# A change to a kernel

A Trainium2 kernel in Tile. Each change is traced through the code before it is run; then its result is given, and at the end why.

## The inputs

From the reference program:

~~~python
D_MODEL = 2048
BATCH = 1
SEQ = 512
DEPTH = 1
MEM_LEN = 256
EPS = 1e-6
NEG = -1e30
BIG = 1e30
NSA_HEADS = 8
NSA_KV_HEADS = 2
NSA_GROUP = NSA_HEADS // NSA_KV_HEADS
NSA_DK = 128
NSA_DV = 128
CMP_LEN = 32
CMP_STRIDE = 16
CMP_HIDDEN = 256
SEL_BLOCK = 64
SEL_TOP = 16
WINDOW = 512
NSA_QBLOCK = 64
GLA_HEADS = 4
GLA_DK = 128
GLA_DV = 256
GLA_GATE_RANK = 16
GLA_GATE_NORM = 16.0
GLA_CHUNK = 64
D_MIX = NSA_HEADS * NSA_DV + GLA_HEADS * GLA_DV
MEM_HEADS = 4
MEM_DH = 128
D_FF = -(-8 * D_MODEL // (3 * 256)) * 256
IN_SIZES = (
    NSA_HEADS * NSA_DK,
    NSA_KV_HEADS * NSA_DK, NSA_KV_HEADS * NSA_DV,
    NSA_KV_HEADS * NSA_DK, NSA_KV_HEADS * NSA_DV,
    NSA_KV_HEADS * NSA_DK, NSA_KV_HEADS * NSA_DV,
    3 * NSA_HEADS,
    GLA_HEADS * GLA_DK, GLA_HEADS * GLA_DK,
    GLA_HEADS * GLA_DV,
    GLA_GATE_RANK,
    GLA_HEADS * GLA_DV,
)
D_IN = sum(IN_SIZES)
kernel_name = 'hymba_nsa_gla_alibi_memory_block'
~~~

The reference program's inputs, by name, type and shape:

~~~text
x: float32 [1, 512, 2048]
mem: float32 [1, 256, 2048]
g_mix: float32 [1, 2048]
w_in: float32 [1, 2048, 5672]
b_nsa_gate: float32 [1, 24]
g_q: float32 [1, 128]
g_kc: float32 [1, 128]
g_ks: float32 [1, 128]
g_kw: float32 [1, 128]
pe_k: float32 [1, 32, 128]
pe_v: float32 [1, 32, 128]
w_ck1: float32 [1, 4096, 256]
w_ck2: float32 [1, 256, 128]
w_cv1: float32 [1, 4096, 256]
w_cv2: float32 [1, 256, 128]
g_nsa_out: float32 [1, 128]
w_gk2: float32 [1, 16, 512]
b_gk: float32 [1, 512]
g_gla_out: float32 [1, 256]
w_out: float32 [1, 2048, 2048]
g_cross: float32 [1, 2048]
g_mem: float32 [1, 2048]
w_cq: float32 [1, 2048, 512]
w_ck: float32 [1, 2048, 512]
w_cv: float32 [1, 2048, 512]
g_cq: float32 [1, 128]
g_ck: float32 [1, 128]
w_co: float32 [1, 512, 2048]
g_ffn: float32 [1, 2048]
w_gu: float32 [1, 2048, 11264]
w_down: float32 [1, 5632, 2048]
~~~

## The kernel

This version passes the check below. Lines that stand in the diff are not repeated here, as marked.

~~~python
import math
from contextlib import ExitStack
import numpy as np
import concourse.bass as bass
import concourse.tile as tile
from concourse import mybir
from concourse._compat import with_exitstack
F32 = mybir.dt.float32
F32R = mybir.dt.float32r
U32 = mybir.dt.uint32
AF = mybir.ActivationFunctionType
OP = mybir.AluOpType
AX = mybir.AxisListType
T = 512
D = 2048
KT = D // 128
MEM = 256
NT = T // 128
D_FF = 5632
NF = D_FF // 128
FCH = 11
FT = NF // FCH
# ... lines 23 to 31 stand in the diff
for _name, _w in (("g_mix", 16), ("g_cross", 16), ("g_mem", 16), ("g_ffn", 16), ("g_q", 1), ("g_kc", 1),
                  ("g_ks", 1), ("g_kw", 1), ("g_nsa", 1), ("g_gla", 2), ("b_gk", 4), ("g_cq", 1), ("g_ck", 1),
                  ("b_gate", 1), ("pe_k", 32), ("pe_v", 32), ("eps", 1), ("one", 1), ("valid", 4)):
    SV[_name] = (_n, _n + _w)
    _n += _w
NSV = _n
@with_exitstack
def hybrid_block(ctx: ExitStack, tc: tile.TileContext, x_t, mem_t, sv, cmat, mreset, umask, w_a, w_gate, w_b,
                 w_gk2, w_c1, w_c2, w_out, w_cq, w_ck, w_cv, w_co, w_gu, w_down, y_t):
# ... lines 41 to 52 stand in the diff
    def split(hi, lo, src, gain=None):
        if gain is None:
            S.copy(hi, src)
            V.tensor_sub(lo, src, hi)
        else:
            S.activation(hi, src, AF.Copy, scale=gain)
            V.scalar_tensor_tensor(lo, src, gain, hi, op0=OP.mult, op1=OP.subtract)
    def split_row(src, gain=None, tag="X"):
        pair = row(tag, F32R), row(tag, F32R)
        split(*pair, src, gain)
# ... lines 63 to 76 stand in the diff
            c = a % 1024
            return hi[:, c:c + n], lo[:, c:c + n]
    def mm3(ps, lhs, rhs, start, stop):
        mm(ps, lhs[0], rhs[0], start=start, stop=False)
        mm(ps, lhs[0], rhs[1], start=False, stop=False)
# ... lines 82 to 148 stand in the diff
    acc = [bank("mm") for _ in range(NT)]
    for kt in range(KT):
        if kt % 4 == 0:
            w = Weights(w_b[0, kt // 4], 2048)
        xr = row("U")
        nc.sync.dma_start(xr, x_t[:, kt, :])
        xt = split_row(xr, vec("g_mix", kt))
        xg.append(xt)
        if kt == 0:
            S.activation(ss, xr, AF.Square)
        else:
            sq = row("sq")
            S.activation(sq, xr, AF.Square)
            V.tensor_add(ss, ss, sq)
        for i in range(NT):
            mm3(acc[i], part(xt, 128 * i, 128), w(512 * (kt % 4), 512), start=kt == 0, stop=kt == KT - 1)
    rs = token_norm(ss, D)
    rc = token_norm_col(ss, D, NT)
# ... lines 167 to 184 stand in the diff
        return project(Weights(w_a[n], 2048), xg)
    ga = row("U")
    gates = pool.tile([128, NT, 24], F32, name="gates")
    ps = project(Weights(w_gate, 56 * KT), xg, m=56)
    V.tensor_mul(ga[:56], ps, rs[:56])
    sg = row("q1")
    V.tensor_scalar(sg[32:56], ga[32:56], vec("b_gate", p=slice(32, 56)), None, op0=OP.add)
    S.activation(sg[32:56], sg[32:56], AF.Exp, scale=-1.0)
    V.tensor_scalar(sg[32:56], sg[32:56], 1.0, None, op0=OP.add)
    V.reciprocal(sg[32:56], sg[32:56])
    pg = bank()
    for i in range(NT):
        PE.transpose(pg[:, 24 * i:24 * i + 24], sg[32:56, 128 * i:128 * i + 128], ident[32:56, 32:56])
    V.tensor_copy(gates, pg[:, :24 * NT].rearrange("p (i h) -> p i h", h=24))
    gcmp = gates.rearrange("p i (h b) -> p i h b", b=3)[:, :, :, 0]
    va = SV["valid"][0]
    V.tensor_mul(gcmp, gcmp, vecs[:, va:va + NT][:, :, None].to_broadcast([128, NT, NH]))
    mix = [None] * KT
    def gla_prepare(h):
        q, k = row("U"), row("U")
        ps = in_tile(2 * h)
        V.scalar_tensor_tensor(q, ps, HEAD_SCALE, rs, op0=OP.mult, op1=OP.mult)
        ps = in_tile(2 * h + 1)
        V.tensor_mul(k, ps, rs)
        return q, k
    def gla_head(h, q, k):
        c, u = row("U"), row("U")
        pz = bank()
        mm(pz, gk2[:, 128 * h:128 * h + 128], ga[:16], start=True, stop=True)
        b = vec("b_gk", h)
        t1 = row("sq")
        S.activation(t1, pz, AF.Abs, bias=b)
        S.activation(t1, t1, AF.Exp, scale=-1.0)
        S.activation(t1, t1, AF.Ln, bias=one)
        la = row("q1")
        V.tensor_scalar(la, pz, b, 0.0, op0=OP.add, op1=OP.min)
        V.tensor_sub(la, la, t1)
        V.tensor_tensor_scan(c, reset, la, 0.0, op0=OP.mult, op1=OP.add)
        e64 = sb([128, 8], "e64", 2)
        e128 = sb([128, 4], "e128", 2)
        c8 = c.rearrange("p (n s) -> p n s", s=64)
        V.tensor_copy(e64, c8[:, :, 63])
        V.tensor_sub(u.rearrange("p (n s) -> p n s", s=64), e64[:, :, None].to_broadcast([128, 8, 64]), c8)
        at = sb([128, 1280], "P", 2)
        G.memset(at[:, :512], 0.0)
        diag = at[:, :512].rearrange("p (j i) -> p j i", i=128)
        def place(n, ps):
            m = um[n // 4][:, 128 * (n % 4):128 * (n % 4) + 128][:, None, :].to_broadcast([128, NT, 128])
            V.copy_predicated(diag, m, ps.rearrange("p (j i) -> p j i", i=128))
        ps = bank()
        for j in range(NT):
            b = slice(128 * j, 128 * j + 128)
            mm(ps[:, b], k[:, b], q[:, b], start=True, stop=True)
        place(7, ps)
        def level(s, ex):
            def v(t):
                return t.rearrange("p (n t s) -> p n t s", t=2, s=s)
            V.tensor_mul(v(ex)[:, :, 0], v(k)[:, :, 0], v(ex)[:, :, 0])
            V.tensor_mul(v(ex)[:, :, 1], v(q)[:, :, 1], v(ex)[:, :, 1])
            return ex
        for n, s in enumerate(LEVELS):
            ex = row("e")
            e4 = ex.rearrange("p (n t s) -> p n t s", t=2, s=s)
            if s == 64:
                src = [u.rearrange("p (n t s) -> p n t s", t=2, s=s), c.rearrange("p (n t s) -> p n t s", t=2, s=s)]
                sign = 1.0
            else:
                c3 = c.rearrange("p (n s) -> p n s", s=2 * s)
                V.tensor_sub(ex.rearrange("p (n s) -> p n s", s=2 * s), c3,
                             c3[:, :, s - 1:s].to_broadcast([128, T // (2 * s), 2 * s]))
                src = [e4, e4]
                sign = -1.0
            S.activation(e4[:, :, 0], src[0][:, :, 0], AF.Exp, scale=sign / GATE_NORM)
            S.activation(e4[:, :, 1], src[1][:, :, 1], AF.Exp, scale=1.0 / GATE_NORM)
            qk = level(s, ex)
            ps = bank()
            for j in range(NT):
                b = slice(128 * j, 128 * j + 128)
                mm(ps[:, b], qk[:, b], qk[:, b], start=True, stop=True)
            place(n, ps)
        for s, e in ((128, e64), (256, e128)):
            half = s // 2
            ev = e.rearrange("p (n t) -> p n t", t=2)
            cv_ = c.rearrange("p (n t s) -> p n t s", t=2, s=half)[:, :, 1]
            uv_ = u.rearrange("p (n t s) -> p n t s", t=2, s=half)[:, :, 0]
            shp = [128, T // s, half]
            V.tensor_add(cv_, cv_, ev[:, :, 0:1].to_broadcast(shp))
            V.tensor_add(uv_, uv_, ev[:, :, 1:2].to_broadcast(shp))
            if s == 128:
                V.tensor_add(e128, ev[:, :, 0], ev[:, :, 1])
            ex = row("e")
            e4 = ex.rearrange("p (n t s) -> p n t s", t=2, s=s)
            S.activation(e4[:, :, 0], u.rearrange("p (n t s) -> p n t s", t=2, s=s)[:, :, 0], AF.Exp,
                         scale=1.0 / GATE_NORM)
            S.activation(e4[:, :, 1], c.rearrange("p (n t s) -> p n t s", t=2, s=s)[:, :, 1], AF.Exp,
                         scale=1.0 / GATE_NORM)
            qk = level(s, ex)
            ps = bank()
            if s == 128:
                mm(ps[:, 0:128], qk[:, 0:128], qk[:, 128:256], start=True, stop=True)
                mm(ps[:, 128:256], qk[:, 256:384], qk[:, 384:512], start=True, stop=True)
                V.tensor_copy(at[:, 512:640], ps[:, 0:128])
                V.tensor_copy(at[:, 1152:1280], ps[:, 128:256])
            else:
                mm(ps[:, 0:256], qk[:, 0:128], qk[:, 256:512], start=True, stop=True)
                mm(ps[:, 256:512], qk[:, 128:256], qk[:, 256:512], start=True, stop=True)
                V.tensor_copy(at[:, 640:1152], ps)
        return at
    def gla_out(h, at):
        off = (512, 896, 1152)
        os = []
        pn = None
        for m in range(2):
            o = bank()
            col = 256 * (h % 2) + 128 * m
            for j in range(NT):
                v = vl[h // 2][j][:, col:col + 128]
                mm(o[:, 128 * j:128 * j + 128], v, at[:, 128 * j:128 * j + 128], start=j == 0, stop=j in (0, 3))
                if j < 3:
# ... lines 304 to 331 stand in the diff
            p8 = vecs[:, a:a + 8][:, :, None].to_broadcast([128, 8, 31])
            for kv in range(2):
                src = us[kv].rearrange("p (n l) -> p l n", l=16)
# ... lines 335 to 343 stand in the diff
        V.tensor_scalar(h1, h1, 1.0, None, op0=OP.add)
        V.reciprocal(h1, h1)
        V.tensor_mul(h1, pre, h1)
        pt = bank()
        for m in range(2):
            PE.transpose(pt[:, 64 * m:64 * m + 64], h1[:, 128 * m:128 * m + 128], ident[:64, :64])
        ht = sb([128, 2, 64], "ht", 1)
        V.tensor_copy(ht, pt[:, :128].rearrange("p (m n) -> p m n", n=64))
        return ht
    def short_rows(n):
        us = []
        for kv in range(2):
            ps = in_tile(n + kv)
            u = row("U")
# ... lines 358 to 395 stand in the diff
        sm = sb([128, 3, NT], "sm", 2)
# ... lines 397 to 404 stand in the diff
        V.tensor_sub(pc, mn[:, 0, :][:, :, None].to_broadcast([128, NT, 32]), pc)
        S.activation(pc, pc, AF.Exp)
        V.reduce_sum(sm[:, 0, :], pc, axis=AX.X)
        ps_ = []
        for b in range(2):
            p = sb([128, 1280], "P", 2)
# ... lines 411 to 417 stand in the diff
                S.activation(pi, pi, AF.Exp, bias=mn[:, 1 + b, i:i + 1], scale=-1.0,
                             accum_out=sm[:, 1 + b, i:i + 1])
            ps_.append(p)
        cf = sb([128, 3, NT], "cf", 2)
        V.reciprocal(cf, sm)
        V.tensor_mul(cf, cf, gates[:, :, 3 * h:3 * h + 3].rearrange("p i b -> p b i"))
        V.tensor_mul(pc, pc, cf[:, 0, :][:, :, None].to_broadcast([128, NT, 32]))
# ... lines 425 to 460 stand in the diff
        nsa_head(h)
    for m in range(8):
        ps = in_tile(24 + m)
        r1, e = row("q1"), row("e")
        V.tensor_mul(r1, ps, rs)
        S.activation(e, r1, AF.Exp, scale=-1.0)
# ... lines 467 to 488 stand in the diff
            S.activation(ss, xr, AF.Square)
        else:
            sq = row("sq")
            S.activation(sq, xr, AF.Square)
            V.tensor_add(ss, ss, sq)
    mixp = [split_row(t) for t in mix]
    xs = []
    for m in range(KT):
# ... lines 497 to 504 stand in the diff
        ps = project(Weights(w_out[m], 2048), mixp)
# ... lines 506 to 527 stand in the diff
        mn = sb([128, 3, NT], "mn", 2)
        halves = []
        for a in range(2):
            s = bank()
            for i in range(2):
                mm(s[:, MEM * i:MEM * i + MEM], cq[h][:, 128 * (2 * a + i):128 * (2 * a + i) + 128], ck[h],
                   start=True, stop=True)
            p = row("e")
            V.tensor_reduce(mn[:, 0, 2 * a:2 * a + 2], s.rearrange("p (i n) -> p i n", i=2), axis=AX.X, op=OP.max,
                            negate=True)
            for i in range(2):
                j = 2 * a + i
                S.activation(p[:, MEM * i:MEM * i + MEM], s[:, MEM * i:MEM * i + MEM], AF.Exp,
                             bias=mn[:, 0, j:j + 1], scale=1.0, accum_out=sm[:, 0, j:j + 1])
            V.reciprocal(mn[:, 1, 2 * a:2 * a + 2], sm[:, 0, 2 * a:2 * a + 2])
            for i in range(2):
                j = 2 * a + i
                pi = p[:, MEM * i:MEM * i + MEM]
                V.tensor_scalar(pi, pi, mn[:, 1, j:j + 1], None, op0=OP.mult)
            halves.append(p)
        o = bank()
        for b in range(2):
            tp = bank()
            for i in range(NT):
                c = MEM * (i % 2) + 128 * b
                PE.transpose(tp[:, 128 * i:128 * i + 128], halves[i // 2][:, c:c + 128], ident)
            pt = row("U")
            (S.copy if b else V.tensor_copy)(pt, tp)
            mm(o, cv[b][:, 128 * h:128 * h + 128], pt, start=b == 0, stop=b == 1)
        oc.append(split_row(o, tag="U"))
    ss = row("ss")
    x2g = []
    for mq in range(4):
        w = Weights(w_co[mq], 2048)
        for mi in range(4):
            m = 4 * mq + mi
            ps = bank("mm")
            for h in range(4):
                mm3(ps, w(512 * h + 128 * mi, 128), oc[h], start=h == 0, stop=h == 3)
            residual(m, ps, xs[m], ss)
            x2g.append(split_row(xs[m], vec("g_ffn", m)))
    rs = token_norm(ss, D)
    def gate_up(f):
        pg = project(Weights(w_gu[2 * f], 2048), x2g)
        pu = project(Weights(w_gu[2 * f + 1], 2048), x2g)
        g1, s1 = row("q1"), row("sq")
        V.tensor_mul(g1, pg, rs)
        S.activation(s1, g1, AF.Silu)
        V.tensor_mul(s1, s1, rs)
        V.tensor_mul(g1, pu, s1)
        return split_row(g1, tag="U")
    def down(c, hs):
        for mq in range(4):
            w = Weights(w_down[c, mq], 2048)
            for mi in range(4):
                m = 4 * mq + mi
                ps = bank("mm")
                for f in range(FT):
                    mm3(ps, w(512 * mi + 128 * f, 128), hs[f], start=f == 0, stop=f == FT - 1)
                V.tensor_add(xs[m], ps, xs[m])
                if c == FCH - 1:
                    nc.sync.dma_start(y_t[m], xs[m])
    hs = []
    for f in range(NF):
        hs.append(gate_up(f))
        if f % FT == 0 and f:
            down(f // FT - 1, hs[f - FT:f])
    down(FCH - 1, hs[-FT:])
_OUT = (16, 128, 512)
def _a_tiles(w):
    k, n = w.shape
    return np.ascontiguousarray(w.reshape(k // 128, 128, n // 128, 128).transpose(2, 1, 0, 3)).reshape(
        n // 128, 128, k)
def _b_group(w):
    return np.ascontiguousarray(w.reshape(4, 4, 128, w.shape[1]).transpose(0, 2, 1, 3)).reshape(4, 128, -1)
# ... lines 603 to 619 stand in the diff
        um[:, a] = (j // (2 * s) == i // (2 * s)) & (j % (2 * s) < s) & (i % (2 * s) >= s)
    um[:, 7] = j == i
    return cm, reset, um.reshape(128, 1024)
def _pack(inputs):
    a = {k: np.asarray(v) for k, v in inputs.items()}
    f = np.float32
    w_in = a["w_in"][0]
    cols = {}
    o = 0
    for name, n in (("q", 1024), ("k_c", 256), ("v_c", 256), ("k_s", 256), ("v_s", 256), ("k_w", 256), ("v_w", 256),
                    ("g", 24), ("q_l", 512), ("k_l", 512), ("v_l", 1024), ("a_l", 16), ("r_l", 1024)):
        cols[name] = w_in[:, o:o + n]
        o += n
    tiles = []
    for h in range(GH):
        tiles += [cols["q_l"][:, 128 * h:128 * h + 128], cols["k_l"][:, 128 * h:128 * h + 128]]
    for name in ("k_c", "v_c", "k_s", "k_w", "q", "r_l"):
        tiles.append(cols[name])
    w_a = _a_tiles(np.concatenate(tiles, axis=1))
    wg = np.zeros((D, 56), f)
    wg[:, 0:16] = cols["a_l"]
    wg[:, 32:56] = cols["g"]
    w_gate = np.ascontiguousarray(wg.reshape(KT, 128, 56).transpose(1, 0, 2)).reshape(128, KT * 56)
    w_b = np.stack([_b_group(cols["v_l"][:, :512]), _b_group(cols["v_l"][:, 512:]),
                    _b_group(np.concatenate([cols["v_s"], cols["v_w"]], axis=1))])
    def col(v):
        return v.reshape(-1, 128).T
    sv = np.zeros((128, NSV), f)
    def put(name, v):
        s = SV[name]
        sv[:, s[0]:s[1]] = v
    for name in ("g_mix", "g_cross", "g_mem", "g_ffn", "g_q", "g_kc", "g_ks", "g_kw", "b_gk", "g_cq", "g_ck"):
        put(name, col(a[name][0]))
    put("g_nsa", col(a["g_nsa_out"][0]))
    put("g_gla", col(a["g_gla_out"][0]))
    sv[32:56, SV["b_gate"][0]] = a["b_nsa_gate"][0]
    put("pe_k", a["pe_k"][0].T)
    put("pe_v", a["pe_v"][0].T)
    put("eps", 1e-6)
    put("one", 1.0)
    put("valid", (np.arange(128)[:, None] + 128 * np.arange(4)[None, :] >= 31).astype(f))
    def c1(w):
        return np.ascontiguousarray(w.reshape(4, 8, 128, 256).transpose(0, 2, 1, 3)).reshape(4, 128, 2048)
    def c2(w):
        return w.reshape(2, 128, 128).transpose(1, 0, 2)
    gu = a["w_gu"][0]
    wgu = np.ascontiguousarray(gu.reshape(KT, 128, 2, NF, 128).transpose(3, 2, 1, 0, 4)).reshape(2 * NF, 128, 2048)
    dn = a["w_down"][0]
    wdn = np.ascontiguousarray(dn.reshape(FCH, FT, 128, 4, 4, 128).transpose(0, 3, 2, 4, 1, 5)).reshape(
        FCH, 4, 128, 2048)
    co = np.ascontiguousarray(a["w_co"][0].reshape(4, 128, 4, 512).transpose(2, 1, 0, 3)).reshape(4, 128, 2048)
    cm, reset, um = _constants()
    return {
        "x_t": np.ascontiguousarray(a["x"][0].T.reshape(KT, 128, T).transpose(1, 0, 2)),
        "mem_t": np.ascontiguousarray(a["mem"][0].T.reshape(KT, 128, MEM).transpose(1, 0, 2)).reshape(128, KT * MEM),
        "sv": sv, "cmat": cm, "mreset": reset, "umask": um, "w_a": w_a, "w_gate": w_gate, "w_b": w_b,
        "w_gk2": np.ascontiguousarray(a["w_gk2"][0]),
        "w_c1": np.stack([c1(a["w_ck1"][0]), c1(a["w_cv1"][0])]),
        "w_c2": np.ascontiguousarray(np.stack([c2(a["w_ck2"][0]), c2(a["w_cv2"][0])], axis=1)),
        "w_out": _a_tiles(a["w_out"][0]), "w_cq": _a_tiles(a["w_cq"][0]), "w_ck": _a_tiles(a["w_ck"][0]),
        "w_cv": _b_group(a["w_cv"][0]), "w_co": co, "w_gu": wgu, "w_down": wdn,
    }
def kernel(**inputs):
    import concourse.bacc as bacc
    from concourse.bass_utils import run_bass_kernel_spmd
    arrays = _pack(inputs)
    nc = bacc.Bacc("TRN2", target_bir_lowering=False, num_devices=1)
    args = [nc.dram_tensor(k, v.shape, mybir.dt.from_np(v.dtype), kind="ExternalInput").ap()
            for k, v in arrays.items()]
    args.append(nc.dram_tensor("out_0_dram", _OUT, F32, kind="ExternalOutput").ap())
    with tile.TileContext(nc) as tc:
        hybrid_block(tc, *args)
    r = run_bass_kernel_spmd(nc, [arrays], core_ids=[0])
    y = r.results[0]["out_0_dram"].reshape(D, T)
    return np.ascontiguousarray(y.T).reshape(1, T, D)
~~~

## The check

Each version is built for the chip and then run in the instruction-level simulator with its race detector on. The run must end, and the outputs must be finite and agree with the reference within bounds. A version can fail by a data race, a semaphore race, a deadlock, NaN or inf, wrong values, a read of memory that it has not written, or a refusal by the build. The simulator fills memory that was never written with NaN and refuses most reads of bytes that still belong to an earlier tile. Tile gives a tile its slot at its first write; tiles of one tag take their slots in the order in which the code first writes them, while other ready work may be reordered; a deadlock over slots is found when the kernel is built.

## Change 1, to the kernel above

~~~diff
--- before.py
+++ after.py
@@ -23,9 +23,11 @@
 NH = 8
 GH = 4
 GATE_NORM = 16.0
+EPS = 1e-6
 HEAD_SCALE = 128.0 ** -0.5
 LEVELS = (64, 32, 16, 8, 4, 2, 1)
 POFF = (0, 128, 384, 768)
+PTB = 1
 TOFF = (0, 512, 896, 1152)
 SV = {}
 _n = 0
@@ -41,12 +43,13 @@
     nc = tc.nc
     V, S, G, PE = nc.vector, nc.scalar, nc.gpsimd, nc.tensor
     pool = ctx.enter_context(tc.tile_pool(name="sb", bufs=1))
+    dram = ctx.enter_context(tc.tile_pool(name="dram", bufs=12, space=bass.MemoryType.DRAM))
     psp = ctx.enter_context(tc.tile_pool(name="ps", bufs=1, space=bass.MemoryType.PSUM))
     def sb(shape, tag, bufs, dt=F32):
         return pool.tile(shape, dt, name=tag, tag=tag, bufs=bufs)
     def bank(tag="at"):
         return psp.tile([128, 512], F32, name=tag, tag=tag, bufs=4)
-    BUFS = {"X": 32, "U": 26, "e": 2, "q1": 2, "sq": 2, "rs": 2, "nb": 1, "ss": 1}
+    BUFS = {"X": 32, "U": 25, "e": 2, "q1": 2, "sq": 3, "sh": 1, "sl": 1, "rs": 2, "nb": 1, "ss": 1}
     def row(tag, dt=F32):
         return sb([128, 512], tag, BUFS[tag], dt)
     mm = PE.matmul
@@ -63,14 +66,14 @@
         return pair
     class Weights:
         def __init__(self, src, cols):
-            raw = sb([128, 2048], "w", 2)
-            nc.sync.dma_start(raw[:, :cols], src)
             self.parts = []
             with tc.high_priority(offset=400):
                 for a in range(0, cols, 1024):
                     b = min(a + 1024, cols)
+                    raw = sb([128, 1024], "w", 3)
+                    nc.sync.dma_start(raw[:, :b - a], src[:, a:b])
                     hi, lo = sb([128, 1024], "wh", 3, F32R), sb([128, 1024], "wl", 3, F32R)
-                    split(hi[:, :b - a], lo[:, :b - a], raw[:, a:b])
+                    split(hi[:, :b - a], lo[:, :b - a], raw[:, :b - a])
                     self.parts.append((hi, lo))
         def __call__(self, a, n):
             hi, lo = self.parts[a // 1024]
@@ -82,67 +85,122 @@
         mm(ps, lhs[1], rhs[0], start=False, stop=stop)
     def part(pair, a, n):
         return pair[0][:, a:a + n], pair[1][:, a:a + n]
-    def weights(src, cols):
-        w = sb([128, 2048], "w", 2)[:, :cols]
-        nc.sync.dma_start(w, src)
-        return w
     vecs = pool.tile([128, NSV], F32, name="vecs")
-    cm = pool.tile([128, 896], F32, name="cm")
+    cm = pool.tile([128, 768], F32, name="cm")
     um = [row("U").bitcast(U32) for _ in range(2)]
     gk2 = row("U")[:16]
     reset = row("U")
-    c2 = pool.tile([128, 2, 2, 128], F32, name="c2")
     S.dma_start(vecs, sv)
     S.dma_start(cm, cmat)
     for i in range(2):
         S.dma_start(um[i], umask[:, 512 * i:512 * i + 512])
     S.dma_start(reset, mreset)
     S.dma_start(gk2, w_gk2)
-    S.dma_start(c2, w_c2)
     S.preload_act_table_set("natural_log_exp_and_others")
-    ident, ones = cm[:, 0:128], cm[:, 128:256]
-    dist, cdist = cm[:, 256:768], cm[:, 768:896]
+    ident = cm[:, 0:128]
+    ones_r = pool.tile([128, 128], F32R, name="ones_r")
+    dist, cdist = cm[:, 128:640], cm[:, 640:768]
     def vec(name, i=0, p=slice(0, 128)):
         a = SV[name][0] + i
         return vecs[p, a:a + 1]
     eps, one = vec("eps"), vec("one")
+    S.activation(ones_r, ident, AF.Copy, bias=1.0, scale=0.0)
     gains = pool.tile([128, 2], F32, name="gains")
     V.tensor_scalar(gains[:, 0:1], vec("g_q"), -HEAD_SCALE, None, op0=OP.mult)
     V.tensor_scalar(gains[:, 1:2], vec("g_cq"), HEAD_SCALE, None, op0=OP.mult)
     g_q, g_cq = gains[:, 0:1], gains[:, 1:2]
-    def inv_rms(dst, src, n, p=slice(0, 128)):
-        S.activation(dst, src, AF.Ln, bias=eps[p], scale=1.0 / n)
+    def inv_rms(dst, src, n, tmp):
+        S.activation(dst, src, AF.Ln, bias=eps, scale=1.0 / n)
         S.activation(dst, dst, AF.Exp, scale=-0.5)
+        S.activation(tmp, dst, AF.Square)
+        V.scalar_tensor_tensor(tmp, src, n * EPS, tmp, op0=OP.add, op1=OP.mult)
+        V.tensor_scalar(tmp, tmp, -0.5 / n, 1.5, op0=OP.mult, op1=OP.add)
+        V.tensor_mul(dst, dst, tmp)
+    def column_sums(sq, cols=T):
+        hi, lo = row("sh", F32R)[:, :cols], row("sl", F32R)[:, :cols]
+        split(hi, lo, sq)
+        ps = bank()[:, :cols]
+        mm(ps, ones_r, hi, start=True, stop=False)
+        mm(ps, ones_r, lo, start=False, stop=True)
+        return ps
     def token_norm(ss, n, cols=T):
-        ps = bank()
-        mm(ps[:, :cols], ones, ss, start=True, stop=True)
         rs = row("rs")[:, :cols]
-        inv_rms(rs, ps[:, :cols], n)
+        inv_rms(rs, column_sums(ss, cols), n, row("sq")[:, :cols])
         return rs
     def token_norm_col(ss, n, tiles):
         ps = bank()
         for i in range(tiles):
-            mm(ps[:, i:i + 1], ss[:, 128 * i:128 * i + 128], ones[:, 0:1], start=True, stop=True)
+            mm(ps[:, i:i + 1], ss[:, 128 * i:128 * i + 128], one, start=True, stop=True)
         rc = sb([128, 4], "rc", 2)[:, :tiles]
-        inv_rms(rc, ps[:, :tiles], n)
+        inv_rms(rc, ps[:, :tiles], n, sb([128, 4], "rt", 1)[:, :tiles])
         return rc
     def head_norm(ps, rs, gain, dst, cols=T):
         q1 = row("q1")[:, :cols]
         V.tensor_mul(q1, ps, rs)
         sq = row("sq")[:, :cols]
         S.activation(sq, q1, AF.Square)
-        pn = bank()[:, :cols]
-        mm(pn, ones, sq, start=True, stop=True)
-        r = row("sq")[:, :cols]
-        inv_rms(r, pn, 128)
-        V.scalar_tensor_tensor(dst, q1, gain, r, op0=OP.mult, op1=OP.mult)
+        pn = column_sums(sq, cols)
+        r, t = row("sq")[:, :cols], row("sq")[:, :cols]
+        inv_rms(r, pn, 128, t)
+        if isinstance(dst, tuple):
+            V.scalar_tensor_tensor(t, q1, gain, r, op0=OP.mult, op1=OP.mult)
+            split(*dst, t)
+        else:
+            V.scalar_tensor_tensor(dst, q1, gain, r, op0=OP.mult, op1=OP.mult)
     def project(w, src, cols=T, m=128):
         ps = bank("mm")
         for kt in range(len(src)):
-            f = mm3 if isinstance(w, Weights) else mm
-            lhs = w(m * kt, m) if isinstance(w, Weights) else w[:, m * kt:m * kt + m]
-            f(ps[:m, :cols], lhs, src[kt], start=kt == 0, stop=kt == len(src) - 1)
+            mm3(ps[:m, :cols], w(m * kt, m), src[kt], start=kt == 0, stop=kt == len(src) - 1)
         return ps[:m, :cols]
+    def natural(src, lhs, cols, dsts, scale):
+        acc = [bank("mm") for _ in dsts]
+        for kq in range(4):
+            w = Weights(src[kq], 4 * cols)
+            for k in range(4):
+                kt = 4 * kq + k
+                for i in range(len(dsts)):
+                    mm3(acc[i][:, :cols], lhs(kt, i), w(cols * k, cols), start=kt == 0, stop=kt == KT - 1)
+        for i, d in enumerate(dsts):
+            r = scale() if i == 0 else r
+            if isinstance(d, tuple):
+                split(*d, acc[i][:, :cols], r[:, i:i + 1])
+            else:
+                S.activation(d, acc[i][:, :cols], AF.Copy, scale=r[:, i:i + 1])
+    mg = []
+    ssm = row("ss")
+    for kq in range(4):
+        t = sb([128, 1024], "w", 3)
+        nc.sync.dma_start(t, mem_t[:, 1024 * kq:1024 * kq + 1024])
+        for k2 in range(2):
+            pair = row("X", F32R), row("X", F32R)
+            for k in range(2):
+                kt = 4 * kq + 2 * k2 + k
+                p = part(pair, MEM * k, MEM)
+                split(*p, t[:, MEM * (2 * k2 + k):MEM * (2 * k2 + k) + MEM], vec("g_mem", kt))
+                mg.append(p)
+            a = t[:, 512 * k2:512 * k2 + 512]
+            if kq + k2 == 0:
+                S.activation(ssm, a, AF.Square)
+            else:
+                sq = row("sq")
+                S.activation(sq, a, AF.Square)
+                V.tensor_add(ssm, ssm, sq)
+    sm_ = ssm[:, :MEM]
+    def mem_scale():
+        V.tensor_add(sm_, sm_, ssm[:, MEM:])
+        return token_norm_col(sm_, D, 2)
+    cv = [row("U") for _ in range(2)]
+    natural(w_cv, lambda kt, i: part(mg[kt], 128 * i, 128), 512, cv, mem_scale)
+    rsm = token_norm(sm_, D, MEM)
+    ck = [row("U") for _ in range(2)]
+    for h in range(4):
+        ps = project(Weights(w_ck[h], 2048), mg, MEM)
+        head_norm(ps, rsm, vec("g_ck"), ck[h // 2][:, MEM * (h % 2):MEM * (h % 2) + MEM], MEM)
+    memkv = []
+    for t in ck + cv:
+        d = dram.tile([128, 512], F32, name="memkv")
+        nc.sync.dma_start(d, t)
+        memkv.append(d)
     xg = []
     ss = row("ss")
     vl = []
@@ -167,18 +225,6 @@
     vl.append([row("U") for _ in range(NT)])
     for i in range(NT):
         V.tensor_scalar(vl[0][i], acc[i], rc[:, i:i + 1], None, op0=OP.mult)
-    def natural(src, lhs, cols, dsts, scale, load=Weights):
-        acc = [bank("mm") for _ in dsts]
-        for kq in range(4):
-            w = load(src[kq], 4 * cols)
-            for k in range(4):
-                kt = 4 * kq + k
-                for i in range(len(dsts)):
-                    f = mm3 if load is Weights else mm
-                    rhs = w(cols * k, cols) if load is Weights else w[:, cols * k:cols * k + cols]
-                    f(acc[i][:, :cols], lhs(kt, i), rhs, start=kt == 0, stop=kt == KT - 1)
-        for i, d in enumerate(dsts):
-            S.activation(d, acc[i][:, :cols], AF.Copy, scale=scale[:, i:i + 1])
     def x_lhs(kt, i):
         return part(xg[kt], 128 * i, 128)
     def in_tile(n):
@@ -304,28 +350,30 @@
                     n = 128 * (3 - j)
                     mm(o[:, 128 * j + 128:512], v, at[:, off[j]:off[j] + n], start=j == 0, stop=False)
             os.append(o)
-        pn = bank()
-        for m in range(2):
-            sq = row("sq")
-            S.activation(sq, os[m], AF.Square)
-            mm(pn, ones, sq, start=m == 0, stop=m == 1)
+        sq, s1 = row("sq"), row("sq")
+        S.activation(sq, os[0], AF.Square)
+        S.activation(s1, os[1], AF.Square)
+        V.tensor_add(sq, sq, s1)
+        pn = column_sums(sq)
         r = row("sq")
-        inv_rms(r, pn, 256)
+        inv_rms(r, pn, 256, row("sq"))
         for m in range(2):
             t = row("U")
             V.scalar_tensor_tensor(t, os[m], vec("g_gla", m), r, op0=OP.mult, op1=OP.mult)
-            mix[8 + 2 * h + m] = t
+            d = dram.tile([128, 512], F32, name="gla")
+            nc.sync.dma_start(d, t)
+            mix[8 + 2 * h + m] = d
     for h in range(GH):
         q, k = gla_prepare(h)
-        if h == 1:
+        if h == 2:
             vl.append([row("U") for _ in range(NT)])
-            natural(w_b[1], x_lhs, 512, vl[1], rc)
+            natural(w_b[1], x_lhs, 512, vl[1], lambda: rc)
         at = gla_head(h, q, k)
         gla_out(h, at)
     def compress(which, us, pe):
         acc = bank()
         for lu in range(4):
-            w = weights(w_c1[which, lu], 2048)
+            w = Weights(w_c1[which, lu], 2048)
             blk = row("U").rearrange("p (l n) -> p l n", n=64)
             G.memset(blk, 0.0)
             a = SV[pe][0] + 8 * lu
@@ -335,9 +383,10 @@
                 l0 = 8 * (lu % 2)
                 n0 = lu // 2
                 V.tensor_add(blk[:, :, 32 * kv:32 * kv + 31], src[:, l0:l0 + 8, n0:n0 + 31], p8)
+            pair = split_row(blk.rearrange("p l n -> p (l n)"), tag="U")
             for l in range(8):
-                mm(acc[:64, :256], blk[:, l, :], w[:, 256 * l:256 * l + 256],
-                   start=lu == 0 and l == 0, stop=lu == 3 and l == 7)
+                mm3(acc[:64, :256], part(pair, 64 * l, 64), w(256 * l, 256),
+                    start=lu == 0 and l == 0, stop=lu == 3 and l == 7)
         pre = acc[:64, :256]
         h1 = sb([64, 256], "h1", 1)
         S.activation(h1, pre, AF.Exp, scale=-1.0)
@@ -358,38 +407,40 @@
             V.tensor_mul(u, ps, rs)
             us.append(u)
         return us
-    kc = pool.tile([128, 64], F32, name="kc")
+    c2 = row("U").rearrange("p (a m d) -> p a m d", a=2, m=2)
+    nc.sync.dma_start(c2, w_c2)
+    kc = pool.tile([128, 64], F32R, name="kch"), pool.tile([128, 64], F32R, name="kcl")
     ht = compress(0, short_rows(8), "pe_k")
     pk = bank()
     for m in range(2):
         mm(pk[:, :64], c2[:, 0, m, :], ht[:, m, :], start=m == 0, stop=m == 1)
     sk = sb([128, 64], "sk", 1)
     S.activation(sk, pk[:, :64], AF.Square)
-    pn = bank()
-    mm(pn[:, :64], ones, sk, start=True, stop=True)
+    pn = column_sums(sk, 64)
     rk = sb([128, 64], "rk", 1)
-    inv_rms(rk, pn[:, :64], 128)
-    V.scalar_tensor_tensor(kc, pk[:, :64], vec("g_kc"), rk, op0=OP.mult, op1=OP.mult)
-    vc = pool.tile([32, 2, 128], F32, name="vc")
+    inv_rms(rk, pn[:, :64], 128, sk)
+    V.scalar_tensor_tensor(sk, pk[:, :64], vec("g_kc"), rk, op0=OP.mult, op1=OP.mult)
+    split(*kc, sk)
+    vc = pool.tile([32, 256], F32R, name="vch"), pool.tile([32, 256], F32R, name="vcl")
     ht = compress(1, short_rows(10), "pe_v")
     pv = bank()
     for kv in range(2):
         for m in range(2):
             mm(pv[:32, 128 * kv:128 * kv + 128], ht[:, m, 32 * kv:32 * kv + 32], c2[:, 1, m, :],
                start=m == 0, stop=m == 1)
-    V.tensor_copy(vc, pv[:32, :256].rearrange("p (a b) -> p a b", b=128))
+    split(*vc, pv[:32, :256])
     keys = [[None, None], [None, None]]
     for b in range(2):
         for kv in range(2):
             ps = in_tile(12 + 2 * b + kv)
-            keys[b][kv] = row("U")
+            keys[b][kv] = row("U", F32R), row("U", F32R)
             head_norm(ps, rs, vec(("g_ks", "g_kw")[b]), keys[b][kv])
-    vsw = [row("U") for _ in range(NT)]
-    natural(w_b[2], x_lhs, 512, vsw, rc)
+    vsw = [(row("U", F32R), row("U", F32R)) for _ in range(NT)]
+    natural(w_b[2], x_lhs, 512, vsw, lambda: rc)
     def nsa_head(h):
         kv = h // 4
         slope = 2.0 ** -(h + 1)
-        qn = row("U")
+        qn = row("U", F32R), row("U", F32R)
         head_norm(in_tile(16 + h), rs, g_q, qn)
         nb = row("nb")
         V.tensor_scalar(nb, dist, slope, None, op0=OP.mult)
@@ -397,8 +448,7 @@
         mn = sb([128, 3, NT], "mn", 2)
         psc = bank()
         for i in range(NT):
-            mm(psc[:, 32 * i:32 * i + 32], qn[:, 128 * i:128 * i + 128], kc[:, 32 * kv:32 * kv + 32],
-               start=True, stop=True)
+            mm3(psc[:, 32 * i:32 * i + 32], part(qn, 128 * i, 128), part(kc, 32 * kv, 32), start=True, stop=True)
         pc = sb([128, NT, 32], "pc", 2)
         V.scalar_tensor_tensor(pc.rearrange("p i n -> p (i n)"), cdist, slope, psc[:, :128], op0=OP.mult, op1=OP.add)
         V.tensor_reduce(mn[:, 0, :], pc, axis=AX.X, op=OP.min)
@@ -411,7 +461,7 @@
             for i in range(NT):
                 n = 128 * (i + 1)
                 s = bank()
-                mm(s[:, :n], qn[:, 128 * i:128 * i + 128], keys[b][kv][:, :n], start=True, stop=True)
+                mm3(s[:, :n], part(qn, 128 * i, 128), part(keys[b][kv], 0, n), start=True, stop=True)
                 pi = p[:, POFF[i]:POFF[i] + n]
                 V.tensor_tensor_reduce(pi, s[:, :n], nb[:, 512 - n:], scale=1.0, scalar=3e38, op0=OP.add,
                                        op1=OP.min, accum_out=mn[:, 1 + b, i:i + 1])
@@ -425,36 +475,35 @@
         pct = bank()
         for i in range(NT):
             PE.transpose(pct[:32, 128 * i:128 * i + 128], pc[:, i, :], ident)
-        pcs = row("U")[:32]
-        S.copy(pcs, pct[:32])
+        pcs = row("U", F32R)[:32], row("U", F32R)[:32]
+        split(*pcs, pct[:32])
         pts = []
         for b in range(2):
             for i in range(NT):
                 n = 128 * (i + 1)
                 pi = ps_[b][:, POFF[i]:POFF[i] + n]
                 V.tensor_scalar(pi, pi, cf[:, 1 + b, i:i + 1], None, op0=OP.mult)
-            pt = sb([128, 1280], "PT", 2)
+            pt = sb([128, 1280], "PH", PTB, F32R), sb([128, 1280], "PL", PTB, F32R)
             for j in range(NT):
                 n = 128 * (NT - j)
                 tp = bank()
                 for i in range(j, NT):
                     PE.transpose(tp[:, 128 * (i - j):128 * (i - j) + 128],
                                  ps_[b][:, POFF[i] + 128 * j:POFF[i] + 128 * j + 128], ident)
-                (S.copy if j % 2 else V.tensor_copy)(pt[:, TOFF[j]:TOFF[j] + n], tp[:, :n])
+                split(*part(pt, TOFF[j], n), tp[:, :n])
             pts.append(pt)
         o = bank()
-        mm(o, vc[:, kv, :], pcs, start=True, stop=False)
+        mm3(o, part(vc, 128 * kv, 128), pcs, start=True, stop=False)
         for b in range(2):
             for j in range(NT):
                 col = 256 * b + 128 * kv
-                mm(o[:, 128 * j:], vsw[j][:, col:col + 128], pts[b][:, TOFF[j]:TOFF[j] + 128 * (NT - j)],
-                   start=False, stop=b == 1 and j == NT - 1)
+                mm3(o[:, 128 * j:], part(vsw[j], col, 128), part(pts[b], TOFF[j], 128 * (NT - j)),
+                    start=False, stop=b == 1 and j == NT - 1)
         sq = row("sq")
         S.activation(sq, o, AF.Square)
-        pn = bank()
-        mm(pn, ones, sq, start=True, stop=True)
+        pn = column_sums(sq)
         r = row("sq")
-        inv_rms(r, pn, 128)
+        inv_rms(r, pn, 128, row("sq"))
         mix[h] = row("U")
         V.scalar_tensor_tensor(mix[h], o, vec("g_nsa"), r, op0=OP.mult, op1=OP.mult)
     for h in range(NH):
@@ -467,22 +516,10 @@
         V.tensor_scalar(e, e, 1.0, None, op0=OP.add)
         V.reciprocal(e, e)
         V.tensor_mul(r1, r1, e)
-        V.tensor_mul(mix[8 + m], mix[8 + m], r1)
-    mg = []
-    ssm = row("ss")[:, :MEM]
-    for kq in range(4):
-        t = sb([128, 1280], ("P", "PT")[kq % 2], 2)[:, :1024]
-        nc.sync.dma_start(t, mem_t[:, 1024 * kq:1024 * kq + 1024])
-        for k in range(4):
-            mt = t[:, 256 * k:256 * k + 256]
-            if kq + k == 0:
-                S.activation(ssm, mt, AF.Square)
-            else:
-                sq = row("sq")[:, :MEM]
-                S.activation(sq, mt, AF.Square)
-                V.tensor_add(ssm, ssm, sq)
-            V.tensor_scalar(mt, mt, vec("g_mem", 4 * kq + k), None, op0=OP.mult)
-            mg.append(mt)
+        t = row("U")
+        nc.sync.dma_start(t, mix[8 + m])
+        V.tensor_mul(t, t, r1)
+        mix[8 + m] = t
     def residual(m, ps, xr, ss):
         V.tensor_add(xr, ps, xr)
         if m == 0:
@@ -497,8 +534,6 @@
         t = row("U")
         nc.sync.dma_start(t, x_t[:, m, :])
         xs.append(t)
-    rsm = token_norm(ssm, D, MEM)
-    rcm = token_norm_col(ssm, D, 2)
     ss = row("ss")
     x1g = []
     for m in range(KT):
@@ -506,22 +541,16 @@
         residual(m, ps, xs[m], ss)
         x1g.append(split_row(xs[m], vec("g_cross", m)))
     rs = token_norm(ss, D)
+    ckt, cv = [row("U") for _ in range(2)], [row("U") for _ in range(2)]
+    for t, d in zip(ckt + cv, memkv):
+        nc.sync.dma_start(t, d)
+    ck = [ckt[h // 2][:, MEM * (h % 2):MEM * (h % 2) + MEM] for h in range(4)]
     cq = []
     for h in range(4):
         ps = project(Weights(w_cq[h], 2048), x1g)
         t = row("U")
         head_norm(ps, rs, g_cq, t)
         cq.append(t)
-    ck = []
-    for h in range(4):
-        if h % 2 == 0:
-            t2 = row("U")
-        ps = project(weights(w_ck[h], 2048), mg, MEM)
-        t = t2[:, MEM * (h % 2):MEM * (h % 2) + MEM]
-        head_norm(ps, rsm, vec("g_ck"), t, MEM)
-        ck.append(t)
-    cv = [row("U") for _ in range(2)]
-    natural(w_cv, lambda kt, i: mg[kt][:, 128 * i:128 * i + 128], 512, cv, rcm, weights)
     oc = []
     for h in range(4):
         sm = sb([128, 3, NT], "sm", 2)
@@ -603,17 +632,16 @@
 def _constants():
     f = np.float32
     p = np.arange(128)
-    cm = np.zeros((128, 896), f)
+    cm = np.zeros((128, 768), f)
     cm[:, 0:128] = np.eye(128, dtype=f)
-    cm[:, 128:256] = 1.0
     d = p[:, None] + 384 - np.arange(512)[None, :]
-    cm[:, 256:768] = np.where(d >= 0, d, 1e33)
+    cm[:, 128:640] = np.where(d >= 0, d, 1e33)
     reset = np.zeros((128, 512), f)
     reset[:] = np.arange(512) % 64 != 0
     t = p[:, None, None] + 128 * np.arange(4)[None, :, None]
     n = np.arange(32)[None, None, :]
     cd = np.where((t >= 16 * n + 31) & (n < 31), t - (16 * n + 15.5), 1e33)
-    cm[:, 768:896] = cd.reshape(128, 128)
+    cm[:, 640:768] = cd.reshape(128, 128)
     j, i = p[:, None], p[None, :]
     um = np.zeros((128, 8, 128), np.uint32)
     for a, s in enumerate(LEVELS):
~~~

### Trace

1. The diff in order.
 - Constants: `EPS`, `PTB = 1`.
 - Pools: a DRAM pool with 12 bufs; `U` 26→25, `sq` 2→3, new `sh`, `sl`.
 - `Weights`: raw tile becomes [128,1024], tag `w`, 3 bufs; `weights` removed.
 - Constant tiles: `cm` 896→768 columns, `ones` becomes `ones_r`, `c2` moves to `U`.
 - Norms: a Newton step with `tmp` in `inv_rms`; new `column_sums`; `head_norm` may write a pair.
 - The memory branch moves to the front, its K/V spilled to DRAM (`memkv`).
 - GLA: outputs go to DRAM; `vl[1]` is loaded at h == 2.
 - `compress`, `kc`, `vc`, `keys`, `vsw`, `qn`, `pcs` become F32R pairs.
 - `nsa_head`: `PT` (2 bufs) becomes `PH` and `PL` (`PTB` bufs each).
 - Late reloads of `mix[8+m]` and `memkv`; host constants shifted.

2. Constants. The host writes eye at 0:128, dist at 128:640, cdist at 640:768; the kernel slices `cm[:, 128:640]` and `cm[:, 640:768]`. They agree. `S.activation(ones_r, ident, AF.Copy, bias=1.0, scale=0.0)` gives 0·ident+1 = 1, after `cm` is loaded. The Trainium skill gives scale·in+bias for ACTIVATE. No printed line still reads `ones` or calls `weights`.

3. SBUF per partition, in bytes. Rows: 32+25+2+2+3+1+1+2+1+1 = 70, so 143360. `w`, `wh`, `wl`: 3·3·4096 = 36864, total 180224. `P` 2·5120 gives 190464. `PH`+`PL` 10240 gives 200704. `cm` 3072, `vecs` 148·4 = 592, `ones_r` 512, `gates` 384 give 205264. `h1` 1024, `ht` 512, `pc` 1024, `sk` and `rk` 512, `kc` pair 512, `vc` pair 2048 give 210896. The tiny tiles (`gains`, `e64`, `e128`, `rc`, `rt`, `sm`, `mn`, `cf`) add about 640 with each slot padded to 32 bytes, and the padding of `vecs` adds 16: about 211552. The limit of 208 KiB is 212992, by the Trainium skill's SBUF page (stated as approximate). It fits with about 1.3 KB left. PSUM is 4 `mm` + 4 `at` = 8 banks.

4. Newton step. tmp = y², then (src + n·EPS)·y², then ·(−0.5/n)+1.5, then y·tmp. With src/n+eps as the argument this is the correct rsqrt refinement. `src` is the only PSUM input of the `scalar_tensor_tensor`. For `kc`, `tmp` is `sk`, already consumed by `column_sums`. In `head_norm`, `sq`, `r`, `t` use three `sq` slots. Closed.

5. Memory branch. `a = t[:, 512 * k2:...]` holds two 256-column kt blocks; eight squares sum into `ssm`, and `mem_scale` folds the halves before `token_norm_col` and `token_norm` read `sm_`. `t` is not scaled in place. `mg` takes 8 pairs = 16 `X` slots. `natural(w_cv...)` reads `w(512*k, 512)`, k = 0..3, inside parts 0,0,1,1. `ss` has one slot: the x branch's sum waits for `ssm`, whose readers need nothing later. The DRAM tiles number 4 + 8 = 12, within 12 bufs even if they share one tag. Each is written before its reload. Closed.

6. `U` slots in the NSA part: keys 8, vsw 8. At h=3: 16 + mix 3 + qn 2 + pcs 2, then mix[3]: 24 at most. At h=7 the kv=0 keys (4) are free: 4+8+7+2+2+1 = 24. Within 25.

7. `U` in cross attention: xs 16, ckt 2, cv 2, cq 4 = 24, plus `pt` = 25. After h=2: xs 16, ckt 1, cv 2, cq 1, oc 4 = 24, and oc[2] wants 2. Does `lo` hang? The h=3 score matmuls release cq[3] and ckt[1]; they need `at` banks while only `o` holds one, so they can go ahead. In the FFN at f=4: 16+8+2 = 26 > 25, but `lo` waits for `down(0)`, whose matmuls need hs[0..3], the `w_down` weights and free `mm` banks, none of which waits for `lo`. No cycle.

8. F32R groups. `mm3(psc[:, 32 * i:32 * i + 32], ..., start=True, stop=True)` opens each group after the previous one has ended; the Trainium skill says `first_mm` clears bits, not data, so finished columns survive. `mm3(o, part(vc...), pcs, start=True, stop=False)` covers all 512 columns before the partial ones. Closed.

9. `PH`/`PL` in `nsa_head`, h=0. For each b: `pt = sb([128, 1280], "PH", PTB, F32R), sb([128, 1280], "PL", PTB, F32R)`, one slot each.
 - b=0: j=0..3 each fill a `tp` bank, and `split(*part(pt, TOFF[j], n), tp[:, :n])` writes pts[0] and frees the bank. PH and PL are now held by pts[0].
 - The readers of pts[0] are the `mm3(o[:, 128 * j:], ..., part(pts[b], ...))` calls, placed after both b trips.
 - b=1, j=0: the transposes write `tp`. The split's `S.copy` into PH is the first write of pts[1] and needs the only PH slot, still held until the last b=0 `mm3`.
 Question: can the b=0 `mm3` calls be brought forward? Their data (vsw, pts[0], vc, pcs) does not depend on pts[1], so this depends on the bank of `o`.

10. The bank of `o`. `o = bank()` has tag `at`, 4 slots, as do the `tp` tiles. The first write of `o` is the `mm3` with `vc`, after the b=1 transposes in the code. First writes within one tag keep code order, so the four `tp` tiles of b=1 take slots before `o`. Count with everything earlier released (scores, `psc`, `pct`, `tp` of b=0): tp(1,0), tp(1,1), tp(1,2), tp(1,3) = 4 of 4. None can be freed: each is freed by a split into pts[1], which has no slot. `o` would be the fifth.

11. The cycle: pts[1] PH waits for pts[0]'s release; that waits for the b=0 `mm3` into `o`; `o` waits for an `at` slot; the slots wait for the splits of `tp`; those wait for pts[1]. Can the `mm` banks help? `o` does not use that tag. Can `tp(1,0)` be freed by half a split? Both `hi` and `lo` go to pts[1], so no. Before the change `PT` had 2 slots, so pts[1] found its own slot and the cycle did not exist. This differs from step 7, where the blocking tile left three `at` banks free.

12. Remaining places. `vl[1]` at h==2: um 2, gk2, reset, ga = 5, plus vl[0] 4, vl[1] 4 and q, k, c, u = 17, within 25. `compress` takes `part(pair, 64 * l, 64)` for l = 0..7, inside 512 columns, and `w(256 * l, 256)` inside one 1024 part each. The `mixp`/`x1g` overlap on `X` closes because the `w_out` projections do not need `x1g`.

13. Weighing. Space (step 3) is narrow but adds up below the limit; values, new reads and DRAM traffic close. Step 11 holds on every schedule that keeps first-write order in `at`, already at head 0, and a slot deadlock is found at build time. The forecast is a deadlock from the single-slot `PH`/`PL` pair.

Verdict before the run: it deadlocks (chance of passing: 4 in 100).

### Result

The version deadlocked.

~~~text
DeadlockException: Deadlock detected!
Tile nb_4514 (needed by I-4515, InstTensorScalarPtr from kernel.py::446) is waiting for a slot of tag 'nb' (without tag= or offset=, a tile's tag is its name) of pool 'sb' (bufs=1); all of that tag's slots are held by nb_4240.
Tile PH_4084 (needed by I-4091, InstTensorCopy from kernel.py::58) is waiting for a slot of tag 'PH' (without tag= or offset=, a tile's tag is its name) of pool 'sb' (bufs=1); all of that tag's slots are held by PH_4056.
Tile at_4108 (needed by I-4109, InstMatmult from kernel.py::83) is waiting for a slot of tag 'at' (without tag= or offset=, a tile's tag is its name) of pool 'ps' (bufs=4); all of that tag's slots are held by at_4086, at_4093, at_4099, at_4104.
Tile q1_4766 (needed by I-4767, InstTensorTensor from kernel.py::139) is waiting for a slot of tag 'q1' (without tag= or offset=, a tile's tag is its name) of pool 'sb' (bufs=2); all of that tag's slots are held by q1_4218, q1_4492.
Tile mm_5813 (needed by I-5814, InstMatmult from kernel.py::83) is waiting for a slot of tag 'mm' (without tag= or offset=, a tile's tag is its name) of pool 'ps' (bufs=4); all of that tag's slots are held by mm_4717, mm_4991, mm_5265, mm_5539.
Tile wh_6081 (needed by I-6083, InstTensorCopy from kernel.py::58) is waiting for a slot of tag 'wh' (without tag= or offset=, a tile's tag is its name) of pool 'sb' (bufs=3); all of that tag's slots are held by wh_5803, wh_5809, wh_6075.
Tile w_6215 (needed by I-6216, InstDMACopy from kernel.py::74) is waiting for a slot of tag 'w' (without tag= or offset=, a tile's tag is its name) of pool 'sb' (bufs=3); all of that tag's slots are held by w_6079, w_6144, w_6150.
If the tiles on a line above must be live at the same time, raise bufs= for their tag or give some of them another tag.
  line 718, in kernel: with tile.TileContext(nc) as tc:
~~~

## Trying a fix

Steps 9 to 11 already found this fault: the message's `PH_4084` is pts[1], the holder `PH_4056` is pts[0], the four `at` holders are the `tp` tiles of b=1, and `at_4108` is `o`. With one slot each for `PH` and `PL`, a repair must let pts[0]'s readers run before pts[1] is written.

~~~diff
--- before.py
+++ after.py
@@ -478,5 +478,6 @@
         pcs = row("U", F32R)[:32], row("U", F32R)[:32]
         split(*pcs, pct[:32])
-        pts = []
+        o = bank()
+        mm3(o, part(vc, 128 * kv, 128), pcs, start=True, stop=False)
         for b in range(2):
             for i in range(NT):
@@ -492,11 +493,7 @@
                                  ps_[b][:, POFF[i] + 128 * j:POFF[i] + 128 * j + 128], ident)
                 split(*part(pt, TOFF[j], n), tp[:, :n])
-            pts.append(pt)
-        o = bank()
-        mm3(o, part(vc, 128 * kv, 128), pcs, start=True, stop=False)
-        for b in range(2):
             for j in range(NT):
                 col = 256 * b + 128 * kv
-                mm3(o[:, 128 * j:], part(vsw[j], col, 128), part(pts[b], TOFF[j], 128 * (NT - j)),
+                mm3(o[:, 128 * j:], part(vsw[j], col, 128), part(pt, TOFF[j], 128 * (NT - j)),
                     start=False, stop=b == 1 and j == NT - 1)
         sq = row("sq")
~~~

`o` now takes its `at` slot before any `tp`, leaving three for the transposes. The b=0 products read `PH` and `PL` before b=1 writes them, so one slot each is enough. The order of the sums in `o` is unchanged, and its bank holds no other tile meanwhile. No space is added; raising `PTB` to 2 would add 10240 bytes to about 211552, past about 208 KiB. The narrow space and a hidden fault in the later `U` slots remain the risks. Chance of passing: 85 in 100.

The patched version passed the check.

The run confirms that with `o` placed before the transposes, one `PH` and one `PL` slot suffice; the patched version was not run on a chip. The patch cures the fault for the check and keeps `PTB = 1`. It gives up one of the four `at` banks while `tp` tiles are made, since `o` is held through both trips. Giving `o` an `mm` bank at its old place is another possible mend, not tried.

## Why change 1 failed

The check states the rule that decides the case: tiles of one tag take their slots at their first writes, in code order. By the scheduling rule of the tile pools, a slot frees only after the last access to its tile. Before the change `PT` had 2 slots, one for each trip of `for b in range(2)`, and these protected the same order of products.

On a chip. The build stops while the instructions are being ordered, so no program exists and nothing reaches a chip.

The trace in hindsight. The forecast was right. Steps 9 to 11 decided it and hold; the message prints the holders and waiters they predict. The sums recount: 70 rows, 148 `vecs` columns, about 211552 bytes, 24 `U` slots at heads 3 and 7. The first run stopped in the build, before it could settle the later doubts. The patched version passed with the `U` slots of step 7, the `X` overlap of step 12 and the values of step 4 as the change left them, so no second fault stood behind this one in the check.

To carry over. When a change takes slots from a tag, find the last reader of the tile whose slot a later tile must take. If that reader stands in the code after the later tile's first write, check whether the reader, or anything it waits for, needs a slot that stays held until the later tile is written.
